# A change to a kernel

A Trainium2 kernel in raw Bass. Each change is traced through the code before it is run; then its result is given, and at the end why.

## The inputs

From the reference program:

~~~python
D_MODEL = 1024
BATCH = 1
SEQ = 512
DEPTH = 2
GRID_W = 64
CTX_LEN = 256
HEAD_DIM = 64
D_MIX = D_MODEL
W_SC = D_MIX // 4
W_CF = D_MIX // 4
W_GA = D_MIX // 4
W_WA = D_MIX - W_SC - W_CF - W_GA
N_HEADS_GA = W_GA // HEAD_DIM
N_KV_GA = N_HEADS_GA // 2
N_HEADS_WA = W_WA // HEAD_DIM
N_KV_WA = N_HEADS_WA // 2
SC_WIDTH = 3
CF_WIDTH = 31
WINDOW = 128
BLOCK = 128
ROPE_THETA = 10000.0
N_GROUPS = 4
N_PER_GROUP = 8
N_EXPERTS = N_GROUPS * N_PER_GROUP
TOP_K = 2
D_EXPERT = D_MODEL // 2
MOE_BLOCK = 128
NORM_EPS = 1e-6
NEG = -1e30
PROJ_SIZES = (W_SC, W_SC, W_SC, 2 * W_CF,
              W_GA, N_KV_GA * HEAD_DIM, N_KV_GA * HEAD_DIM,
              W_WA, N_KV_WA * HEAD_DIM, N_KV_WA * HEAD_DIM)
D_IN = sum(PROJ_SIZES)
kernel_name = 'hybrid_head_group_flow_block'
_drawn_inputs = setup_inputs
def setup_inputs(seed: int = 0) -> dict:
    key = jax.random.key(seed)
    ks = iter(jax.random.split(key, 27))
    L, D = DEPTH, D_MODEL
    def nrm(shape, scale):
        return jax.random.normal(next(ks), shape, jnp.float32) * scale
    def gain(shape):
        return 1.0 + nrm(shape, 0.05)
    return {
        'x': nrm((BATCH, SEQ, D), 1.0),
        'c': nrm((BATCH, D), 1.0),
        'ctx': nrm((BATCH, CTX_LEN, D), 1.0),
        'c_ctx': nrm((D,), 1.0),
        'mod_w': nrm((L, D, 6 * D), 0.5 * D ** -0.5),
        'mod_b': nrm((L, 6 * D), 0.02),
        'norm1_g': gain((L, D)),
        'norm2_g': gain((L, D)),
        'w_in': nrm((L, D, D_IN), D ** -0.5),
        'conv_a_w': nrm((L, SC_WIDTH, W_SC), SC_WIDTH ** -0.5),
        'conv_b_w': nrm((L, CF_WIDTH, W_CF), CF_WIDTH ** -0.5),
        'conv_b_b': nrm((L, W_CF), 0.02),
        'ln_b_g': gain((L, W_CF)),
        'ln_b_b': nrm((L, W_CF), 0.02),
        'qn_c_g': gain((L, HEAD_DIM)),
        'kn_c_g': gain((L, HEAD_DIM)),
        'qn_d_g': gain((L, HEAD_DIM)),
        'kn_d_g': gain((L, HEAD_DIM)),
        'sink_d': nrm((L, N_HEADS_WA), 0.5),
        'w_out': nrm((L, D_MIX, D), D_MIX ** -0.5),
        'rg_w': nrm((L, D, N_GROUPS), D ** -0.5),
        'rg_b': nrm((L, N_GROUPS), 0.01),
        're_w': nrm((L, D, N_EXPERTS), D ** -0.5),
        're_b': nrm((L, N_EXPERTS), 0.01),
        'e_gate': nrm((L, N_EXPERTS, D, D_EXPERT), D ** -0.5),
        'e_up': nrm((L, N_EXPERTS, D, D_EXPERT), D ** -0.5),
        'e_down': nrm((L, N_EXPERTS, D_EXPERT, D), D_EXPERT ** -0.5),
    }
def setup_inputs(seed=0):
    import zlib
    import numpy as np
    out = dict(_drawn_inputs(seed))
    spreads = {}
    factors = {'ctx': 2.824,
     'conv_b_b': 7.803,
     'ln_b_g': 5.269,
     'ln_b_b': 8.0,
     'qn_c_g': 8.0,
     'kn_c_g': 8.0,
     'qn_d_g': 8.0,
     'kn_d_g': 8.0,
     'sink_d': 8.0,
     'rg_b': 52.759,
     're_b': 6.211}
    for name, (base, spread) in spreads.items():
        noise = np.random.default_rng([zlib.crc32(name.encode()), seed]).standard_normal(out[name].shape)
        drawn = base * np.exp(spread * noise) if base else spread * noise
        out[name] = __import__('jax').numpy.asarray(drawn.astype(out[name].dtype))
    for name, factor in factors.items():
        out[name] = (out[name] * factor).astype(out[name].dtype)
    return out
~~~

## The kernel

This version passes the check below. Parts that the changes do not touch are left out, as marked.

~~~python
from contextlib import ExitStack
import concourse.bass as bass
from concourse import mybir
F32 = mybir.dt.float32
I32 = mybir.dt.int32
U32 = mybir.dt.uint32
ACT = mybir.ActivationFunctionType
ALU = mybir.AluOpType
AX = mybir.AxisListType
P = 128
D = 1024
KD = D // P
S = 512
C = 256
DEPTH = 2
XT, CT = S // P, C // P
NT = XT + CT
TOK = S + C
HD = 64
SCALE = HD ** -0.5
W_SC, W_CF, TAPS_A, TAPS_B = 256, 256, 3, 31
NG, NPG = 4, 8
NE = NG * NPG
DE = 512
B = 64
MAXB = NE + 2 * TOK // B
EPS = 1e-6
NEG = -1e30
D_IN = 2304
GRID_W = 64
ROPE_THETA = 10000.0
CONST = {}
_at = 0
for _name, _width in (("ident", P), ("ones", P), ("before", P), ("mask_prev", P), ("mask_next", P),
                      ("cos", XT * HD), ("sin", XT * HD), ("slot", 2 * B), ("limit", 2 * TOK // B // 2),
                      ("token", NT), ("slot_row", 1), ("half", 1), ("select", 2), ("eps", 1)):
    CONST[_name] = (_at, _width)
    _at += _width
N_CONST = _at
SMALL = {}
_at = 0
for _name, _width in (("norm1", KD), ("norm2", KD), ("mod_b", 6 * KD), ("conv_a", 2 * TAPS_A),
                      ("conv_b", 2 * TAPS_B), ("conv_bias", 2), ("ln_g", 2), ("ln_b", 2)):
    SMALL[_name] = (_at, _width)
    _at += _width
N_SMALL = _at
N_ROW = 4 * HD + 4 + NG + NE
# ... lines 48 to 59 stand in the diff
        beside = 2 if n == 9 else 0 if n in (14, 15, 21) else 1
        steps += [step, *mod[:beside]]
        mod = mod[beside:]
    return steps
MOD_FIRST = 4
MOD_CONV = MOD_FIRST + 11
def chunk_of(layer, step):
    kind, n = step
    if kind == "mod":
        return "mod", n // 12, n % 12 * 512, 512
    if kind == "conv":
        first = 768 if n >= 6 else 512 if n >= 4 else 0
        return "w_in", layer, first, 256 if first == 512 else 512
    return "w_in", layer, 1280 + n // NT * 512, 512
def chunks_before_experts(layer):
    chunks = []
    for step in steps_before_attention(layer):
        if chunk_of(layer, step) not in chunks:
            chunks.append(chunk_of(layer, step))
    return chunks + [("w_out", layer, c * 512, 512) for c in range(2)]
CHUNKS = [chunks_before_experts(layer) for layer in range(DEPTH)]
KINDS = ("gate", "up", "down")
HELD = 3
PIECES = [(kind, third) for third in range(HELD) for kind in KINDS]
EXPERTS_AT = [len(range(third, NE, HELD)) for third in range(HELD)]
TURN = [0, len(CHUNKS[0])]
def chunk_slot(layer, j):
    return (TURN[layer] + j) % SLOTS
def piece_slot(layer, kind, third):
    n = PIECES.index((kind, third))
    return (TURN[layer] + len(CHUNKS[layer]) + n) % SLOTS if n < SLOTS else n
def chunks_in(layer, slot):
    return sum(chunk_slot(layer, j) == slot for j in range(len(CHUNKS[layer])))
def pieces_in(layer, slot):
    return sum(EXPERTS_AT[third] for kind, third in PIECES if piece_slot(layer, kind, third) == slot)
def chunk_turn(layer, j):
    slot = chunk_slot(layer, j)
    before = sum(chunks_in(m, slot) + pieces_in(m, slot) for m in range(layer))
    return before + sum(chunk_slot(layer, i) == slot for i in range(j)) + 1
def piece_turn(layer, kind, third):
    slot = piece_slot(layer, kind, third)
    return sum(chunks_in(m, slot) + pieces_in(m, slot) for m in range(layer)) + chunks_in(layer, slot) + 1
def hybrid_flow_block(nc, x, ctx_tokens, conditions, consts, smalls, rows, w_mod, w_in, w_out, w_router,
                      e_gate, e_up, e_down, out):
    stack = ExitStack()
    with stack:
        def sb(name, shape, dt=F32):
            return stack.enter_context(nc.sbuf_tensor(name, shape, dt))
        def sem(name):
            return stack.enter_context(nc.semaphore(name))
        def sems(name):
            return [sem(f"{name}{layer}") for layer in range(DEPTH)]
        h2_dram = [nc.dram_tensor(f"h2_dram{l}", ((TOK, S)[l] * 2, D // 2), F32, kind="Internal").ap() for l in range(DEPTH)]
        y_dram = [nc.dram_tensor(f"y_dram{l}", ((2 * (TOK, S)[l] + B) * 2, D // 2), F32, kind="Internal").ap() for l in range(DEPTH)]
        ring = sb("ring", [P, SLOTS, SLOT])
# ... lines 115 to 121 left out
        cond = sb("cond", [P, KD, 32])
        mod_row = sb("mod_row", [P, 512])
        mod = sb("mod", [P, DEPTH, 6 * KD, 2])
        amp = sb("amp", [P, 2, KD])
# ... lines 126 to 134 left out
        router_w = sb("router_w", [P, KD, NG + NE])
        h1T = r1[:, :].rearrange("p (i k t) -> p i k t", i=NT, k=KD)
# ... lines 137 to 139 left out
        h2T = r1[:, 0:2048].rearrange("p (b k t) -> p b k t", b=2, k=KD)
# ... lines 141 to 194 left out
        ps = stack.enter_context(nc.psum_tensor("ps", [P, 8, 512], F32))
# ... lines 196 to 206 left out
        h1_psum, h1_act, h1_vec = sem("h1_psum"), sem("h1_act"), sem("h1_vec")
# ... lines 208 to 234 left out
        def h1_count(layer, by_vector):
            return NT * layer + (0, len(H1_BY_VECTOR if by_vector else H1_BY_SCALAR))[layer]
# ... lines 237 to 251 left out
        CONV_ACT = {ct: n + 1 for n, ct in enumerate(CONV_ORDER[:8])}
        CONV_MUL = {4: 1, 5: 2}
        CONV_AT = {ct: n for n, ct in enumerate(CONV_ORDER)}
# ... lines 255 to 276 left out
        def _(sp):
# ... lines 278 to 291 left out
            def load_chunk(layer, j):
# ... lines 293 to 295 left out
                sp.dma_start(ring[:, slot, 0:KD * width], src).then_inc(slot_in[slot], 16)
# ... lines 297 to 344 left out
        def _(pe):
# ... lines 346 to 358 left out
                pe.wait_ge(mod_rows, n + 1)
                for t in range(4):
                    at = 8 * n + 2 * t
                    mm = pe.matmul(ps[:, turned_bank(n), at:at + 2], mod_row[:, t * P:(t + 1) * P], cst("select"),
                                   start=True, stop=True)
                mm.then_inc(mod_turned, 1)
            def h1_transposes(layer, first, end):
                for i in range(first, end):
                    pe.wait_ge(xn_ready, NT * layer + i + 1)
                    if i >= 2:
                        pe.wait_ge(h1_act, h1_count(layer, False) + i - 1)
                        pe.wait_ge(h1_vec, h1_count(layer, True) + i - 1)
                    for k in range(KD):
                        at = i % 2 * 1024 + k * P
                        mm = pe.transpose(ps_flat[:, at:at + P], xn[:, i, k * P:(k + 1) * P], ident)
                    mm.then_inc(h1_psum, 1)
            def h1_slice_ready(k):
                if k in H1_BY_VECTOR:
                    pe.wait_ge(h1_vec, NT + H1_BY_VECTOR.index(k) + 1)
                else:
                    pe.wait_ge(h1_act, NT + H1_BY_SCALAR.index(k) + 1)
            def conv_projection(layer, ct):
                _, _, first, _ = chunk_of(layer, ("conv", ct))
                n = chunk_index(layer, ("conv", ct))
                at = CONV_AT[ct]
                if at == 0:
                    pe.wait_ge(h1_act, h1_count(layer, False) + NT)
                    pe.wait_ge(h1_vec, h1_count(layer, True) + NT)
                if at % 4 == 0:
                    wait_chunk(layer, n)
                if at >= 2:
                    pe.wait_ge(conv_act, 8 * layer + at - 1)
                w = chunk_ap(layer, n)
                col = ct * P - first
                for j, t0, tn in streams_of(layer):
                    for k in range(KD):
                        if layer == 0 and at == 0 and j == 0:
                            h1_slice_ready(k)
                        mm = pe.matmul(ps[:, (ct % 2) * 2 + j, 0:tn], w[:, k, col:col + P],
                                       h1T[:, t0 // P:(t0 + tn) // P, k, :], start=(k == 0), stop=(k == KD - 1))
                mm.then_inc(conv_psum[layer], 1)
            def qk_transposes(layer, u):
                i = u % NT
                pe.wait_ge(qk_ready, QKV_UNITS * layer + u + 1)
                if u >= 2:
                    pe.wait_ge(qkT_ready, QKV_UNITS * layer + u - 1)
                elif layer == 0:
                    pe.wait_ge(mod_rows, MOD_CONV)
                    pe.wait_ge(mod_ready, 3)
                for r in range(2 if is_full(layer, i) else 0):
                    pe.transpose(ps[:, 6 + u % 2, r * P:(r + 1) * P], qk[:, r * P:(r + 1) * P], ident)
                pe.transpose(ps[:, 6 + u % 2, 2 * P:3 * P], qk[:, 256:384], ident).then_inc(qkT_psum, 1)
            def qkv_projection(layer, u):
                i = u % NT
# ... lines 413 to 418 stand in the diff
                    pe.wait_ge(mod_rows, MOD_CONV)
                c0 = 0 if is_full(layer, i) else 256
                for k in range(KD):
# ... lines 422 to 428 stand in the diff
                    pe.wait_ge(conv_done[layer], 2 * len(streams_of(layer)))
                    src = catT[:, 2:4, :]
                else:
                    pe.wait_ge(ln_sq, 2 * layer + 2)
                    src = square
                for j, t0, tn in streams_of(layer):
                    for i in range(2):
                        mm = pe.matmul(ps[:, 2 + j, 0:tn], ones, src[:, i, t0:t0 + tn], start=(i == 0), stop=(i == 1))
                mm.then_inc(ln_psum, 1)
            def scores(layer, u, unit):
                i, group, kv, r = unit
                a, b = key_tiles(layer, group, i)
                w = (b - a) * P
                q = qT[:, group * 2 + r, i * P:(i + 1) * P]
                bank = (u % 2) * 2
                if u >= 2:
                    pe.wait_ge(exp_done[layer], u - 1)
                if u == 0 or u == 4:
                    pe.wait_ge(keys_padded[layer], 2 * (group + 1))
                if w:
                    masks = []
                    if group == 1 and i > 0:
                        masks.append((512 - w, cst("mask_prev")))
                    if group == 1 and i < XT - 1:
                        masks.append((512 - P, cst("mask_next")))
                    pe.matmul(ps[:, bank, 512 - w:512], q, kT_pad[:, group, kv, a * P:b * P], start=True, stop=not masks)
                    for m, (at, mask) in enumerate(masks):
                        pe.matmul(ps[:, bank, at:at + P], ident, mask, start=False, stop=m == len(masks) - 1)
                pe.matmul(ps[:, bank + 1, 0:C], q, kT_pad[:, group, kv, S:TOK], start=True, stop=True).then_inc(s_psum[layer], 1)
            def attend(layer, u, unit, last_pT):
                i, group, kv, r = unit
                a, b = key_tiles(layer, group, i)
                tiles = list(range(a, b)) + list(range(XT, NT))
                w = (b - a) * P
                pe.wait_ge(exp_done[layer], u + 1)
                if last_pT:
                    pe.wait_ge(*last_pT)
                for n in range(len(tiles)):
                    at = 512 - w + n * P
                    mm = pe.transpose(ps_flat[:, 2048 + at:2048 + at + P], prob[:, u % 2, at:at + P], ident)
                mm.then_inc(pT_psum[layer], 1)
            def weigh(layer, pair, unit):
                i, group, kv, _ = unit
                a, b = key_tiles(layer, group, i)
                tiles = list(range(a, b)) + list(range(XT, NT))
                w = (b - a) * P
                pe.wait_ge(pT_ready[layer], 2 * pair + 2)
                if pair >= 2:
                    pe.wait_ge(o_ready[layer], pair - 1)
                for n, t in enumerate(tiles):
                    at = 512 - w + n * P
                    for r in range(2):
                        mm = pe.matmul(ps[r * HD:(r + 1) * HD, 6 + pair % 2, 0:P],
                                       v_tok[:, t, group * P + kv * HD:group * P + (kv + 1) * HD],
# ... lines 483 to 486 left out
            def attention(layer):
# ... lines 488 to 492 left out
                qk_transposes(layer, QKV_UNITS - 1)
# ... lines 494 to 504 left out
            def broadcast(layer, b):
# ... lines 506 to 510 left out
                for k in range(KD):
# ... lines 512 to 515 left out
            def h2_transposes(layer, i):
# ... lines 517 to 519 left out
                for k in range(KD):
                    mm = pe.transpose(ps_flat[:, 2048 + k * P:2048 + (k + 1) * P], h2_tok[:, i % 2, k * P:(k + 1) * P], ident)
                mm.then_inc(h2T_psum[layer], 1)
            def logits(layer, i):
# ... lines 524 to 526 left out
                for k in range(KD):
                    mm = pe.matmul(ps[:, 6, i * 36:(i + 1) * 36], h2T[:, i % 2, k, :], router_w[:, k, :],
                                   start=(k == 0), stop=(k == KD - 1))
# ... lines 530 to 566 left out
                pe.matmul(ps[:, 0, 0:tiles * NE], cst("before"), picked[:, 0:tiles, :], start=True, stop=False)
# ... lines 568 to 579 left out
            def experts(layer):
# ... lines 581 to 586 left out
                def side_by_side(bank, width, x, w, k, first, last):
                    for g in range(2):
                        mm = pe.matmul(ps[g * B:(g + 1) * B, bank, 0:width], x, w[:, k, g * width:(g + 1) * width],
                                       start=(k == first), stop=(k == last), tile_position=(0, g * B))
                    return mm
                def weights_in(kind, third, turn):
                    first = 16 * piece_turn(layer, kind, third)
                    pe.wait_ge(slot_in[piece_slot(layer, kind, third)], first + 16 * turn)
                def expert(third, turn):
                    gate, up, down = [piece_ap(layer, kind, third) for kind in KINDS]
                    e = HELD * turn + third
                    first = pe.value_load(blk_table[0:1, bass.ds(e, 1)], min_val=0, max_val=MAXB)
                    end = pe.value_load(blk_table[0:1, bass.ds(e + 1, 1)], min_val=1, max_val=MAXB)
                    with pe.Fori(first, end) as q:
                        pe.wait_ge(xgT_ready[layer], q + 1)
                        weights_in("gate", third, turn)
                        for k in range(KD):
                            mm = side_by_side(0, DE // 2, xgT[:, k % 4, k // 4, :], gate, k, 0, KD - 1)
                        mm.then_inc(gate_psum[layer], 1)
                        weights_in("up", third, turn)
                        for k in range(KD):
                            mm = side_by_side(1, DE // 2, xgT[:, k % 4, k // 4, :], up, k, 0, KD - 1)
                        mm.then_inc(up_psum[layer], 1)
                        pe.wait_ge(gathered[layer], 16 * q + 32)
                        for j in range(3):
                            in_transpose(j)
                        for j in range(2):
                            pe.wait_ge(hid_ready[layer], 2 * q + j + 1)
                            pe.transpose(ps[:, 2 + 3 * j, 0:P], hid[:, j * P:(j + 1) * P], ident).then_inc(hidT_psum[layer], 1)
                            if j == 0:
                                in_transpose(3).then_inc(xgT_psum[layer], 1)
                        pe.wait_ge(y_ready[layer], q + 1)
                        weights_in("down", third, turn)
                        pe.wait_ge(hidT_ready[layer], q + 1)
                        for k in (0, 2):
                            side_by_side(3, D // 2, hidT[:, 0, k // 2, :], down, k, 0, 3)
                        pe.wait_ge(hidT_second[layer], q + 1)
                        for k in (1, 3):
                            mm = side_by_side(3, D // 2, hidT[:, 1, k // 2, :], down, k, 0, 3)
                        mm.then_inc(y_psum[layer], 1)
                pe.wait_ge(gathered[layer], 16)
                in_transposes()
                with pe.Fori(0, NE // HELD) as turn:
                    for third in range(HELD):
                        expert(third, turn)
                for third in range(NE % HELD):
                    expert(third, NE // HELD)
            pe.wait_ge(consts_in, 80)
            pe.wait_ge(cond_ready, 1)
            for layer in range(DEPTH):
                turned = None
                started = False
                for kind, n in steps_before_attention(layer):
                    if kind != "mod" and not started:
# ... lines 641 to 652 stand in the diff
                    if turned is not None:
                        mod_turn(turned)
                        turned = None
                    if kind == "mod":
                        if 1 <= n < MOD_FIRST:
                            h1_transposes(0, 2 * n - 2, 2 * n)
                        if n == MOD_CONV:
                            pe.wait_ge(conv_act, 8 * layer + 8)
                            pe.wait_ge(conv_mul, 2 * layer + 2)
                        mod_sums(n)
                        turned = n
                if layer == 0:
                    pe.wait_ge(mod_ready, 4)
                last_pT = attention(layer)
                pe.wait_ge(*last_pT)
                out_projection(layer)
                for b in range(bc_before(layer, "g2"), len(bc_list(layer))):
                    broadcast(layer, b)
                ranks(layer)
                pe.wait_ge(bc_ready[layer], len(bc_list(layer)))
                lists(layer)
                pe.wait_ge(route_done[layer], 1)
                experts(layer)
        @block.vector
        def _(ve):
            steps = [0]
            def own(ins):
                steps[0] += 1
                ins.then_inc(vec, 1)
            def settle(back=0):
                ve.wait_ge(vec, steps[0] - back)
            def amplitude(layer, name, column, before):
                for j in range(2):
                    ins = nc.vector.scalar_tensor_tensor(out=amp[:, j, :], in0=mod[:, layer, column:column + KD, j],
                                                         scalar=1.0, in1=sml(layer, name), op0=ALU.add, op1=ALU.mult)
                    ins.then_inc(amp_ready[layer], 1)
                ve.wait_ge(amp_ready[layer], before + 2)
            def mod_copy(layer, first, end, n, turned):
                ve.wait_ge(mod_turned, turned)
                bias = sml(layer, "mod_b")[:, 4 * first:4 * end].unsqueeze(2).to_broadcast([P, 4 * (end - first), 2])
                at = 8 * (12 * layer + first)
                nc.vector.tensor_tensor(mod[:, layer, 4 * first:4 * end, :],
                                        ps[:, n, at:at + 8 * (end - first)].rearrange("p (t j) -> p t j", j=2), bias,
                                        ALU.add).then_inc(mod_ready, 1)
            def scale_tokens(layer, i):
                ve.wait_ge(rms_std[layer], i + 1)
                own(nc.vector.reciprocal(rstd[:, i:i + 1], rstd[:, i:i + 1]))
                settle()
                nc.vector.tensor_scalar(xn[:, i, :], xres[:, i, :], rstd[:, i:i + 1], None,
                                        ALU.mult).then_inc(xn_ready, 1)
# ... lines 703 to 709 stand in the diff
                ins.then_inc(h1_vec, 1)
            def turn_half(i):
                ve.wait_ge(h1_psum, i + 1)
                at = i % 2 * 1024 + 512
                nc.vector.tensor_copy(h1T[:, i, KD // 2:KD, :].rearrange("p k t -> p (k t)"),
                                      ps_flat[:, at:at + 512]).then_inc(h1_vec, 1)
            def tokens_in(layer):
                if layer == 0:
                    for i in range(NT):
                        scale_tokens(layer, i)
                        if i >= 3:
                            turn_half(i - 3)
                    for i in range(NT - 3, NT):
                        turn_half(i)
                    mod_copy(0, 0, MOD_FIRST, turned_bank(0), MOD_FIRST)
                    ve.wait_ge(mod_ready, 1)
                    amplitude(layer, "norm1", KD, 0)
                    ve.wait_ge(h1_act, NT)
                    ve.wait_ge(h1_vec, NT)
                    for k in H1_BY_VECTOR:
                        for j, a, b in ((0, 0, XT), (1, XT, NT)):
                            ins = nc.vector.tensor_scalar(h1T[:, a:b, k, :], h1T[:, a:b, k, :], amp[:, j, k:k + 1],
                                                          mod[:, layer, k, j:j + 1], ALU.mult, ALU.add)
                        ins.then_inc(h1_vec, 1)
                    return
                ve.wait_ge(mod_ready, 4)
                amplitude(layer, "norm1", KD, 0)
                for n in range(NT + 2):
                    if n < NT:
                        combine(layer - 1, n)
                    if n - 1 == 4:
                        ve.wait_ge(x_done[layer - 1], NT)
                    if 1 <= n < NT + 1:
                        scale_tokens(layer, n - 1)
                    if n >= 2:
                        modulate(layer, n - 2)
            def clear_pads(layer):
                for pads in ((cx, (0, 1 + S, 2 + S + C), 1), (glu, (0, 15 + S, 30 + S + C), 15)):
                    for at in pads[1]:
                        ins = nc.vector.memset(pads[0][:, :, at:at + pads[2]], 0.0)
                ins.then_inc(pads_ready, 1)
                ve.wait_ge(pads_ready, layer + 1)
            def conv_a_group(layer):
                w = sml(layer, "conv_a")
                for i in range(2):
                    ve.wait_ge(conv_act, 8 * layer + CONV_ACT[2 + i])
                    ve.wait_ge(conv_psum[layer], CONV_AT[4 + i] + 1)
                    for j, t0, tn in streams_of(layer):
                        at = t0 + 1 + j
                        ins = nc.vector.tensor_tensor(cx[:, i, at:at + tn], cx[:, i, at:at + tn],
                                                      ps[:, (i % 2) * 2 + j, 0:tn], ALU.mult)
                    ins.then_inc(conv_mul, 1)
                for i in range(2):
                    ve.wait_ge(conv_mul, 2 * layer + i + 1)
# ... lines 764 to 805 left out
            def rotate(layer, u):
# ... lines 807 to 1090 left out
                nc.vector.tensor_scalar(list_scatter[:, 0:MAXB + 1], empty[:, 0:MAXB + 1], 2.0, half, ALU.mult,
                                        ALU.add).then_inc(route_done[layer], 1)
                settle()
            def experts(layer):
                blocks = ve.value_load(blk_table[0:1, NE:NE + 1], min_val=1, max_val=MAXB)
                def turn_in():
                    nc.vector.tensor_copy(xgT[:, :, :, :].rearrange("p j h t -> p (j h t)"),
                                          ps[:, 4, :]).then_inc(xgT_ready[layer], 1)
                def product(q):
                    ve.wait_ge(silu_ready[layer], q + 1)
                    ve.wait_ge(up_psum[layer], q + 1)
                    for j in range(2):
                        nc.vector.tensor_tensor(hid[:, j * P:(j + 1) * P], silu[:, j * P:(j + 1) * P],
                                                ps[:, 1, j * P:(j + 1) * P], ALU.mult).then_inc(hid_ready[layer], 1)
                    ve.wait_ge(hidT_psum[layer], 2 * q + 1)
                    nc.vector.tensor_copy(hidT[:, 0, :, :].rearrange("p h t -> p (h t)"),
                                          ps[:, 2, 0:P]).then_inc(hidT_ready[layer], 1)
                    ve.wait_ge(xgT_psum[layer], q + 2)
                    turn_in()
                def weighted(q):
                    if layer == 0:
                        nc.vector.tensor_copy(qk_sum[:, 0:1], list_context[:, bass.ds(q, 1)]).then_inc(g2_ready[layer], 1)
                        ve.wait_ge(g2_ready[layer], 2 * q + 1)
                        nc.vector.scalar_tensor_tensor(out=g2_block, in0=g2_rows[:, 1, :], scalar=qk_sum[:, 0:1],
                                                       in1=g2_rows[:, 0, :], op0=ALU.mult, op1=ALU.add).then_inc(g2_ready[layer], 1)
                        ve.wait_ge(g2_ready[layer], 2 * q + 2)
                def rows_out(q):
                    ve.wait_ge(y_psum[layer], q + 1)
                    nc.vector.tensor_tensor(y_rows, ps[:, 3, :], g2_block if layer == 0 else g2_rows[:, 0, :],
                                            ALU.mult).then_inc(y_ready[layer], 1)
                ve.wait_ge(xgT_psum[layer], 1)
                turn_in()
                ve.wait_ge(bc_ready[layer], len(bc_list(layer)))
                if layer == 0:
                    own(nc.vector.tensor_tensor(g2_rows[:, 1, :], g2_rows[:, 1, :], g2_rows[:, 0, :], ALU.subtract))
                settle()
                nc.vector.memset(qk_std[:, 1:2], 0.0).then_inc(y_ready[layer], 1)
                product(0)
                weighted(0)
                rows_out(0)
                with ve.Fori(1, blocks) as q:
                    product(q)
                    weighted(q)
                    ve.wait_ge(scattered[layer], 16 * q)
                    rows_out(q)
            def combine(layer, i):
                y = y_pair[i]
                ve.wait_ge(y_loaded[i], 16 * (layer + 1))
                nc.vector.scalar_tensor_tensor(out=xres[:, i, :], in0=y[:, 0, :], scalar=gates[:, 0, i:i + 1],
                                               in1=xres[:, i, :], op0=ALU.mult, op1=ALU.add).then_inc(y_added[layer], 1)
                ve.wait_ge(y_added[layer], i + 1)
                nc.vector.scalar_tensor_tensor(out=xres[:, i, :], in0=y[:, 1, :], scalar=gates[:, 1, i:i + 1],
                                               in1=xres[:, i, :], op0=ALU.mult, op1=ALU.add).then_inc(x_done[layer], 1)
            ve.wait_ge(consts_in, 80)
            for layer in range(DEPTH):
# ... lines 1146 to 1151 stand in the diff
                conv_a_group(layer)
                if layer == 0:
                    mod_copy(0, MOD_FIRST, 12, turned_bank(MOD_FIRST), MOD_CONV)
                    mod_copy(1, 0, MOD_CONV - 12, turned_bank(MOD_FIRST), MOD_CONV)
# ... lines 1156 to 1162 stand in the diff
                    if u == LN_MEAN:
                        ln_centre(layer)
                    if u == LN_VAR:
                        ln_scale(layer)
                amplitude(layer, "norm2", 4 * KD, 2)
                attention(layer)
                tiles = tiles_of(layer)
                for u in range(2 * tiles):
                    if u > tiles:
                        norm2(layer, u - tiles - 1)
                    residual(layer, u)
                norm2(layer, tiles - 1)
                route(layer)
                experts(layer)
                if layer == DEPTH - 1:
                    for i in range(tiles):
                        combine(layer, i)
        @block.scalar
        def _(ac):
            steps = [0]
            def own(ins):
                steps[0] += 1
                ins.then_inc(act_step, 1)
            def settle():
                ac.wait_ge(act_step, steps[0])
            eps = cst("eps")
            def rms_of_tokens(layer, i):
                if layer == 0:
                    ac.wait_ge(*((latents_in, 16) if i < XT else (context_in, 16)))
                    squares = xn[:, i, :]
                else:
                    ac.wait_ge(x_done[layer - 1], i + 1)
                    squares = y_pair[i][:, 1, :]
                own(nc.scalar.activation(squares, xres[:, i, :], ACT.Square, accum_out=ssq[:, i:i + 1]))
                settle()
                nc.scalar.activation(rstd[:, i:i + 1], ssq[:, i:i + 1], ACT.Sqrt, bias=eps,
                                     scale=1.0 / D).then_inc(rms_std[layer], 1)
            def modulate(layer, i):
                ac.wait_ge(h1_psum, NT * layer + i + 1)
# ... lines 1202 to 1208 stand in the diff
                ins.then_inc(h1_act, 1)
            def turn_half(i):
                ac.wait_ge(h1_psum, i + 1)
                at = i % 2 * 1024
                nc.scalar.copy(h1T[:, i, 0:KD // 2, :].rearrange("p k t -> p (k t)"),
                               ps_flat[:, at:at + 512]).then_inc(h1_act, 1)
            def modulate_slices():
                ac.wait_ge(amp_ready[0], 2)
                ac.wait_ge(h1_act, NT)
                ac.wait_ge(h1_vec, NT)
                for k in H1_BY_SCALAR:
                    for j, a, b in ((0, 0, XT), (1, XT, NT)):
                        ins = nc.scalar.activation(h1T[:, a:b, k, :], h1T[:, a:b, k, :], ACT.Identity,
                                                   bias=mod[:, 0, k, j:j + 1], scale=amp[:, j, k:k + 1])
                    ins.then_inc(h1_act, 1)
            def tokens_in(layer):
                for n in range(NT + 1):
                    if n < NT:
                        rms_of_tokens(layer, n)
                    if n >= 1:
                        modulate(layer, n - 1)
            def mod_sums(n):
                ac.wait_ge(mod_psum[n // 12], n % 12 + 1)
                if n >= 1:
                    ac.wait_ge(mod_turned, n)
                nc.scalar.copy(mod_row[:, :], ps[:, mod_bank(n), :]).then_inc(mod_rows, 1)
            def conv_copies(layer, tiles):
                for ct in tiles:
                    ac.wait_ge(conv_psum[layer], CONV_AT[ct] + 1)
                    if ct == 6:
                        ac.wait_ge(pads_ready, layer + 1)
                    i = ct % 2
                    for j, t0, tn in streams_of(layer):
                        src = ps[:, i * 2 + j, 0:tn]
                        if ct < 2:
                            ins = nc.scalar.copy(catT[:, i, t0:t0 + tn], src)
                        elif ct < 4:
                            ins = nc.scalar.copy(cx[:, i, t0 + 1 + j:t0 + 1 + j + tn], src)
                        elif ct < 8:
                            ins = nc.scalar.copy(glu[:, i, t0 + 15 * (1 + j):t0 + 15 * (1 + j) + tn], src)
                        else:
                            ins = nc.scalar.activation(catT[:, 2 + i, t0:t0 + tn], src, ACT.Sigmoid)
                    ins.then_inc(conv_act, 1)
            def qkv_copies(layer, u):
                group, i = divmod(u, NT)
                full = is_full(layer, i)
# ... lines 1255 to 1261 stand in the diff
                    ac.wait_ge(qk_ready, QKV_UNITS * layer + u)
                nc.scalar.activation(qk_tmp[:, c0:384], ps[:, 4 + u % 2, c0:384], ACT.Square).then_inc(qk_square, 1)
                ac.wait_ge(qk_sums, QKV_UNITS * layer + u + 1)
                nc.scalar.activation(qk_std[:, h0:6], qk_sum[:, h0:6], ACT.Sqrt, bias=eps,
                                     scale=1.0 / HD).then_inc(qk_stds, 1)
            def ln_squares(layer):
                n = S + (C if layer == 0 else 0)
                ac.wait_ge(ln_centred, 3 * layer + 1)
                for i in range(2):
                    nc.scalar.activation(square[:, i, 0:n], catT[:, 2 + i, 0:n], ACT.Square).then_inc(ln_sq, 1)
            def ln_roots(layer):
                n = S + (C if layer == 0 else 0)
                ac.wait_ge(ln_psum, 2 * layer + 2)
                nc.scalar.activation(ln_std[:, 0:n], ps_flat[:, 1024:1024 + n], ACT.Sqrt, bias=eps,
                                     scale=1.0 / W_CF).then_inc(ln_stds[layer], 1)
            def ln_silu(layer):
                n = S + (C if layer == 0 else 0)
                for i in range(2):
                    ac.wait_ge(ln_centred, 3 * layer + i + 2)
                    nc.scalar.activation(catT[:, 2 + i, 0:n], catT[:, 2 + i, 0:n], ACT.Silu,
                                         bias=sml(layer, "ln_b")[:, i:i + 1],
                                         scale=sml(layer, "ln_g")[:, i:i + 1]).then_inc(ln_done[layer], 1)
            def unit_exp(layer, u, unit):
                i, group, kv, r = unit
                a, b = key_tiles(layer, group, i)
                w = (b - a) * P
                base = (u % 2) * 1024
                ac.wait_ge(neg_max[layer], u + 1)
                if u >= 2:
                    ac.wait_ge(pT_psum[layer], u - 1)
                if u >= 4:
                    ac.wait_ge(inv_ready[layer], u - 3)
                nc.scalar.activation(prob[:, u % 2, 512 - w:TOK], ps_flat[:, base + 512 - w:base + TOK], ACT.Exp,
                                     bias=stat[:, u % 4, 0:1], scale=SCALE,
                                     accum_out=stat[:, u % 4, 1:2]).then_inc(exp_done[layer], 1)
                if group == 1:
                    h = 2 * kv + r
                    nc.scalar.activation(stat[:, u % 4, 2:3], row[:, layer, 4 * HD + h:4 * HD + h + 1], ACT.Exp,
                                         bias=stat[:, u % 4, 0:1]).then_inc(sink_exp[layer], 1)
            def unit_pT(layer, u, unit):
                i, group, _, _ = unit
                a, b = key_tiles(layer, group, i)
                w = (b - a) * P
                ac.wait_ge(pT_psum[layer], u + 1)
                if u >= 2:
                    ac.wait_ge(o_psum[layer], u // 2)
                nc.scalar.copy(probT[:, u % 2, 512 - w:TOK], ps_flat[:, 2048 + 512 - w:2048 + TOK]).then_inc(pT_ready[layer], 1)
            def pad_keys(layer, group):
                ac.wait_ge(qkT_ready, QKV_UNITS * layer + NT * (group + 1))
                ac.wait_ge(qkv_psum, QKV_UNITS * layer + QKV_UNITS)
                ac.wait_ge(keys_zeroed[layer], 4)
                for half, kv in ((slice(0, HD), 0), (slice(HD, P), 1)):
                    nc.scalar.copy(kT_pad[half, group, kv, :], kT[half, group, :]).then_inc(keys_padded[layer], 1)
            def attention(layer):
# ... lines 1316 to 1377 left out
            for layer in range(DEPTH):
# ... lines 1379 to 1381 left out
                for kind, n in steps_before_attention(layer):
# ... lines 1383 to 1397 left out
                    if kind == "conv" and n in CONV_ACT:
                        conv_copies(layer, [n])
                    if kind == "qkv":
# ... lines 1401 to 1520 left out
def kernel(**inputs):
# ... lines 1522 to 1531 left out
    def columns_by_partition(v, *ends):
        layers = v.shape[0]
        parts = [v[:, :, a:b].reshape(layers, KD, P, b - a).transpose(0, 2, 1, 3).reshape(layers, -1)
# ... lines 1535 to 1537 left out
    for layer in range(DEPTH):
# ... lines 1539 to 1567 left out
~~~

## The check

Each version is built for the chip and then run in the instruction-level simulator with its race detector on. The run must end, and the outputs must be finite and agree with the reference within bounds. A version can fail by a data race, a semaphore race, a deadlock, NaN or inf, wrong values, a read of memory that it has not written, or a refusal by the build. The simulator fills memory that was never written with NaN and refuses most reads of bytes that still belong to an earlier tile.

## Change 1, to the kernel above

~~~diff
--- before.py
+++ after.py
@@ -48,12 +48,13 @@
 SLOTS = 6
 SLOT = 4096
 QKV_UNITS = 2 * NT
+QKV_AHEAD = 2
 CONV_ORDER = (6, 7, 8, 9, 0, 1, 2, 3, 4, 5)
 def steps_before_attention(layer):
     conv = [("conv", ct) for ct in CONV_ORDER]
     qkv = [("qkv", u) for u in range(QKV_UNITS)]
     if layer:
-        return conv + qkv
+        return qkv[:QKV_AHEAD] + conv + qkv[QKV_AHEAD:]
     mod = [("mod", n) for n in range(12 * DEPTH)]
     steps, mod = mod[:MOD_FIRST], mod[MOD_FIRST:]
     for n, step in enumerate(conv + qkv):
@@ -413,6 +414,9 @@
                 n = chunk_index(layer, ("qkv", u))
                 if i == 0:
                     wait_chunk(layer, n)
+                if layer and u < QKV_AHEAD:
+                    pe.wait_ge(h1_act, h1_count(layer, False) + u + 1)
+                    pe.wait_ge(h1_vec, h1_count(layer, True) + u + 1)
                 if u >= 2:
                     pe.wait_ge(qk_scaled, QKV_UNITS * layer + u - 1)
                 elif layer == 0 and u == 1:
@@ -422,7 +426,7 @@
                     mm = pe.matmul(ps[:, 4 + u % 2, c0:512], h1T[:, i, k, :], chunk_ap(layer, n)[:, k, c0:512],
                                    start=(k == 0), stop=(k == KD - 1))
                 mm.then_inc(qkv_psum, 1)
-                if u >= 1:
+                if u >= (1 + QKV_AHEAD if layer else 1):
                     qk_transposes(layer, u - 1)
             def ln_sums(layer, which):
                 if which == 0:
@@ -641,12 +645,16 @@
                         if turned is not None:
                             mod_turn(turned)
                             turned = None
-                        if layer:
-                            h1_transposes(layer, 0, NT)
                         started = True
                     if kind == "conv":
+                        if layer and n == CONV_ORDER[0]:
+                            h1_transposes(layer, 2 * QKV_AHEAD, NT)
                         conv_projection(layer, n)
+                        if layer and CONV_AT[n] < QKV_AHEAD:
+                            qk_transposes(layer, CONV_AT[n])
                     if kind == "qkv":
+                        if layer and n < QKV_AHEAD:
+                            h1_transposes(layer, 2 * n, 2 * n + 2)
                         qkv_projection(layer, n)
                         if n in (LN_MEAN, LN_VAR):
                             ln_sums(layer, 0 if n == LN_MEAN else 1)
@@ -703,7 +711,7 @@
             def modulate(layer, i):
                 ve.wait_ge(h1_psum, NT * layer + i + 1)
                 j = 0 if i < XT else 1
-                for k in range(KD // 2, KD):
+                for k in range(5, KD):
                     at = i % 2 * 1024 + k * P
                     ins = nc.vector.tensor_scalar(h1T[:, i, k, :], ps_flat[:, at:at + P], amp[:, j, k:k + 1],
                                                   mod[:, layer, k, j:j + 1], ALU.mult, ALU.add)
@@ -1146,6 +1154,9 @@
                 own(nc.vector.tensor_scalar(nsink[:, layer, :], row[:, layer, 4 * HD:4 * HD + 4], -1.0, None, ALU.mult))
                 tokens_in(layer)
                 clear_pads(layer)
+                if layer:
+                    for u in range(QKV_AHEAD):
+                        rotate(layer, u)
                 glu_product(layer)
                 for tap in range(TAPS_EARLY):
                     conv_b_tap(layer, tap)
@@ -1156,7 +1167,8 @@
                 for u in range(QKV_UNITS):
                     if layer == 0 and u == QKV_UNITS - 1:
                         mod_copy(1, MOD_CONV - 12, 12, turned_bank(MOD_CONV), 24)
-                    rotate(layer, u)
+                    if layer == 0 or u >= QKV_AHEAD:
+                        rotate(layer, u)
                     if TAPS_EARLY + u < TAPS_B:
                         conv_b_tap(layer, TAPS_EARLY + u)
                     store_qk(layer, u)
@@ -1202,7 +1214,7 @@
                 j = 0 if i < XT else 1
                 if i == 0:
                     ac.wait_ge(amp_ready[layer], 2)
-                for k in range(KD // 2):
+                for k in range(5):
                     at = i % 2 * 1024 + k * P
                     ins = nc.scalar.activation(h1T[:, i, k, :], ps_flat[:, at:at + P], ACT.Identity,
                                                bias=mod[:, layer, k, j:j + 1], scale=amp[:, j, k:k + 1])
@@ -1255,7 +1267,7 @@
                 c0 = 0 if full else 256
                 h0 = 0 if full else 4
                 ac.wait_ge(qkv_psum, QKV_UNITS * layer + u + 1)
-                if u == 0:
+                if u == (QKV_AHEAD if layer else 0):
                     ac.wait_ge(conv_mul, 2 * layer + 2)
                 own(nc.scalar.copy(v_tok[:, i, group * P:(group + 1) * P], ps[:, 4 + u % 2, 384:512]))
                 if u >= 1:
~~~

### Trace

**Step 1. The hunks in order.**
- Lines 48-57: `QKV_AHEAD = 2`. Layer 1's steps become qkv 0, 1, the ten conv tiles, then qkv 2..11. `CHUNKS[1]`, `chunk_slot` and `chunk_turn` follow.
- `qkv_projection`: new waits on `h1_act` and `h1_vec` for layer 1, u < 2. `qk_transposes(u-1)` inside it now starts at u = 3.
- PE main loop: layer 1's `h1_transposes` are split 0-1, 2-3, 4-5. `qk_transposes(1, 0)` and `(1, 1)` follow conv positions 0 and 1.
- Vector `modulate`: k in 5..7 instead of 4..7, reading `ps_flat` and writing `h1T`.
- Vector main loop: `rotate(1, 0)` and `rotate(1, 1)` move before `glu_product`.
- Scalar `modulate`: k in 0..4 instead of 0..3.
- Scalar `qkv_copies`: the `conv_mul` wait moves to u = 2 in layer 1.

**Step 2. Chunks of layer 1.** The order is w_in 1280, 768, 0, 512, then 1792, then two of w_out: seven chunks, as before. Conv positions 0, 4 and 8 call `wait_chunk`, matching tiles 6, 0 and 4 and chunks 768, 0 and 512. qkv 0 waits for chunk 1280 and qkv 6 for 1792. With six slots, the seventh chunk shares chunk 1280's slot, whose last reader is qkv 5. The lines that release slots are left out. The turn numbers themselves come from the same list and stay consistent.

**Step 3. Do the new h1 waits name the right counts?** `h1_count(1, ...)` is NT plus that engine's slice count. PE waits for that plus u+1. `modulate` increments each semaphore once per tile, on its last k. At u = 0 the value is base+1, so both engines have finished tile 0; at u = 1 it is base+2. The five/three split does not alter the number of increments. All eight k of tile u are therefore written before the projection reads `h1T[:, u, k, :]`.

**Step 4. Can PE and the other engines wait on each other for ever?** PE in layer 1 transposes tiles 0 and 1, projects u = 0, transposes 2 and 3 (waiting for tiles 0 and 1 to be modulated), projects u = 1, transposes 4 and 5, then runs conv tile 6. Both other engines run `tokens_in(1)` first, which of PE's layer 1 work needs only these transposes. Bank 4 or 5 is free to fill without a consumer, since u < 2 takes no `qk_scaled` wait.

After conv tile 6, PE waits for `qk_ready >= 13`. Scalar's first step is now `qkv_copies(1, 0)`, and vector's is `rotate(1, 0)` after `clear_pads`; neither depends printedly on a conv result. Scalar at u = 1 waits for `qk_ready >= 13`, which `rotate(1, 0)` gives. Conv position 2 waits for `conv_act >= 9`, given once scalar gets past its two qkv steps. At u = 2, scalar needs `conv_mul >= 4`, from `conv_a_group(1)`, which depends on conv tiles PE has already issued. No cycle appears in the printed lines.

**Step 5. Transposes of Q and K.** Units 0 and 1 go to banks 6 and 7 after conv positions 0 and 1. Unit 2 is transposed at u = 3 and waits for `qkT_ready >= 13`, given by work in the vector loop after `conv_a_group`. Units 3..10 follow at u = 4..11, and unit 11 in `attention`. Every unit is transposed once, in order.

`qk` has one buffer. Previously `store_qk(1, 0)` stood between `rotate(1, 0)` and `rotate(1, 1)`; now nothing printed does. Whether `rotate` itself waits for `qkT_psum` is left out, so this stays open.

**Step 6. The `conv_mul` wait.** Layer 1's v_tok writes at u = 0 and 1 now precede the conv products. The layout of `v_tok` and what it may overlap are left out. No printed line shows an overlap. This too stays open.

**Step 7. The projection banks.** `h1_transposes` uses `i % 2 * 1024 + k * P`, banks 0-1 or 2-3. Projections use 4 and 5. So tiles 2-3 may be transposed while u = 0 is being read; the banks are disjoint. Conv tile 6 writes PSUM only after `h1_act` and `h1_vec` reach all NT tiles, so the last modulate reads are complete.

**Step 8. Who reads which bank in `modulate`?** A bank holds 512 fp32. For i = 0 the offsets are k*128: k = 0..3 lie in 0..511, bank 0; k = 4..7 lie in 512..1023, bank 1. For i = 1 they are 1024..1535 (bank 2) and 1536..2047 (bank 3). The old split at `KD // 2` = 4 followed that edge exactly: scalar had the even bank and vector the odd one.

The new scalar loop `for k in range(5)` reads k = 4 at 512..639, in bank 1. The new vector loop `for k in range(5, KD)` reads 640..1023, also bank 1. Both cover all 128 partitions, hence the same quadrants.

Is anything ordering the two? Scalar waits `h1_psum >= NT*layer + i + 1`, and for i = 0 also `amp_ready[layer] >= 2`. Vector waits on the same `h1_psum` value. Neither waits for the other's `h1_act` or `h1_vec`, and those increments arrive only after the last k. For i = 1 the shared bank is 3; for i = 4 it is 1 again; for i = 5, 3.

Do two reads matter? The Trainium skill's PSUM page says any two engines touching one bank and quadrant at once raise `PSUM_COLLISION`, scalar read against vector read included, even at disjoint columns, and colliding reads return wrong data. Different columns give no protection.

**Step 9. Could timing keep them apart?** Scalar reaches k = 4 after four short activations, while vector's three operations start whenever its `combine` and `scale_tokens` work lets it. That is luck, not order. In the other direction, scalar's `modulate` does not wait for vector's of the same tile either. `turn_half` in layer 0 still splits at 512 and stays clean; the layer 0 slices read SBUF. The exposure is in layer 1, all six tiles.

**Step 10. Values and operands.** Each k in 0..7 is modulated exactly once, by the same formula. `amp[:, j, 4:5]` and `mod[:, 1, 4, j:j+1]` are both ready before scalar reads them, through `amp_ready[1] >= 2`. The operands are legal for ScalarE. No wrong-value route appears apart from the collision.

**Step 11. Weighing.** The definite fault is the unordered sharing of banks 1 and 3 by ScalarE and VectorE in layer 1's `modulate`. The possible overwriting of `qk` by `rotate(1, 1)`, and an overlap of `v_tok`, depend on lines not printed and would also be races. Deadlock and value faults find no support. The forecast is a data race, a PSUM bank conflict in `modulate`; the remaining doubt is whether the detector treats two reads as a conflict.

Verdict before the run: it fails with a data race (chance of passing: 17 in 100).

### Result

The version failed with a data race.

~~~text
PsumBankConflict: PSUM bank conflict (core 0): DVE READ(ps) and the earlier Activation READ(ps) both use PSUM bank 1, partitions 0-31, and nothing orders them: the earlier instruction is Activation instruction #350 and engine DVE is only synchronized with Activation instructions through #345.
Prior Instruction I-7469 : ACT Activation out=[dt.float32@r1_set+512:[[6144, 128], [1, 128]]] in=[dt.float32@ps_set+512:[[4096, 128], [1, 128]], dt.float32@mod_set+104:[[192, 128], [1, 1]], dt.float32@amp_set+4:[[16, 128], [1, 1]], 0] func=ActivationFunctionType.Identity  update:S[h1_act]++1
Current Instruction I-5755 : DVE TensorScalarPtr wait:S[h1_psum]>=7 out=[dt.float32@r1_set+640:[[6144, 128], [1, 128]]] in=[dt.float32@ps_set+640:[[4096, 128], [1, 128]], dt.float32@amp_set+5:[[16, 128], [1, 1]], dt.float32@mod_set+106:[[192, 128], [1, 1]]] op0=AluOpType.mult reverse0=False op1=AluOpType.add reverse1=False apply_transpose=False is_tensor_scalar_addr=False is_scalar_tensor_tensor=False is_tensor_tensor_scan=False negate_second_output=False 
~~~

## Why change 1 failed

Another version passed the same check. Against the failing version:

~~~diff
--- before.py
+++ after.py
@@ -711,7 +711,7 @@
             def modulate(layer, i):
                 ve.wait_ge(h1_psum, NT * layer + i + 1)
                 j = 0 if i < XT else 1
-                for k in range(5, KD):
+                for k in range(KD // 2, KD):
                     at = i % 2 * 1024 + k * P
                     ins = nc.vector.tensor_scalar(h1T[:, i, k, :], ps_flat[:, at:at + P], amp[:, j, k:k + 1],
                                                   mod[:, layer, k, j:j + 1], ALU.mult, ALU.add)
@@ -1214,7 +1214,7 @@
                 j = 0 if i < XT else 1
                 if i == 0:
                     ac.wait_ge(amp_ready[layer], 2)
-                for k in range(5):
+                for k in range(KD // 2):
                     at = i % 2 * 1024 + k * P
                     ins = nc.scalar.activation(h1T[:, i, k, :], ps_flat[:, at:at + P], ACT.Identity,
                                                bias=mod[:, layer, k, j:j + 1], scale=amp[:, j, k:k + 1])
~~~

The cause is the uneven split in `modulate`. A PSUM bank holds 512 fp32. For an even tile `at = i % 2 * 1024 + k * P` puts k = 4 at 512, the first column of bank 1. With `for k in range(5)` ScalarE reads 512..639 there, while VectorE's `for k in range(5, KD)` reads 640..1023 of the same bank.

Both engines wait for `h1_psum`. At tile 0 ScalarE waits also for `amp_ready`, which VectorE raises before its `modulate`, so it orders neither read behind the other. The message shows the pair: I-7469 reads `ps_set+512` and updates `h1_act`; I-5755 waits for `S[h1_psum]>=7` and reads `ps_set+640`. The value 7 is NT*1 + 0 + 1, so this is layer 1, tile 0, as k = 4 and k = 5. VectorE is synchronized with Activation only through #345, and the read is #350.

Both hunks restore `KD // 2`: ScalarE keeps k = 0..3 in bank 0 (bank 2 for odd tiles), VectorE k = 4..7 in bank 1 (or 3). That removes the shared bank, so it is a cure. The even split is also what protected the first kernel, where the same waits stood.

The deciding rule is in the message and in the Trainium skill's PSUM page: ScalarE and VectorE on one bank and quadrant at once raise `PSUM_COLLISION`, reads against reads at disjoint columns included, and colliding readers mostly get wrong data. A chip is harmed whenever the two reads overlap in time; that overlap is not run.

The trace in hindsight. Step 8 decided it: it computed the offsets, placed k = 4 in bank 1 and found that neither engine waits for the other's `h1_act` or `h1_vec`. The message confirms tile 0.

Recounted: step 3's base+1 and base+2 hold, since each `modulate` call increments once; step 4's `qk_ready` 13 is 12 + 0 + 1, and `conv_act` 9 is 8 + 2 - 1; `conv_mul` 4 is 2 + 2.

Step 11's doubt whether two reads count as a conflict is settled by the message. Steps 5 and 6 rested on left-out lines: `rotate(1, 1)` over the single `qk`, and the earlier `v_tok` writes. The passing version keeps both arrangements and raised no race, so neither is a fault for the simulator; on a chip, not run. The same goes for step 4's absence of deadlock.

To carry over. When work on a PSUM tile is divided again between ScalarE and VectorE, compute the bank of every slice at the new boundary: a split off a 512-fp32 edge puts both engines on one bank, and where they share a quadrant there, something must order the two, even if both only read disjoint columns.
